# A change to a kernel

A Trainium2 kernel in Tile for eight cores. Each change is traced through the code before it is run; then its result is given, and at the end why.

## The inputs

From the reference program:

~~~python
D_MODEL = 2048
BATCH = 1
SEQ = 256
DEPTH = 1
CTX_LEN = 256
GRID_W = 64
D_CONV = D_MODEL // 2
CONV_WIDTH = 31
CONV_PAD = (CONV_WIDTH - 1) // 2
D_HGRN = D_MODEL // 2
HGRN_HEAD_DIM = 128
HGRN_HEADS = D_HGRN // HGRN_HEAD_DIM
HGRN_CHUNK = 64
D_FF = 4 * D_MODEL
N_MOD = 6
EPS = 1e-6
D_IN = 5 * D_HGRN + 2 * D_CONV + 2 * D_MODEL
kernel_name = 'hybrid_conformer_hgrn2_diffusion_block'
_drawn_inputs = setup_float32
def setup_float32(seed: int = 0) -> dict:
    key = jax.random.key(0)
    ks = jax.random.split(key, 24)
    f32 = jnp.float32
    def nrm(k, shape, scale):
        return jax.random.normal(k, shape, f32) * scale
    def gain(k, shape):
        return 1.0 + 0.05 * jax.random.normal(k, shape, f32)
    return {
        'x': nrm(ks[0], (BATCH, SEQ, D_MODEL), 1.0),
        'c': nrm(ks[1], (BATCH, D_MODEL), 1.0),
        'ctx': nrm(ks[2], (BATCH, CTX_LEN, D_MODEL), 1.0),
        'c_ctx': nrm(ks[3], (D_MODEL,), 1.0),
        'w_mod': nrm(ks[4], (DEPTH, D_MODEL, N_MOD * D_MODEL), 0.5 * D_MODEL ** -0.5),
        'b_mod': nrm(ks[5], (DEPTH, N_MOD * D_MODEL), 0.02),
        'norm_pre_mix': gain(ks[6], (DEPTH, D_MODEL)),
        'norm_post_mix': gain(ks[7], (DEPTH, D_MODEL)),
        'norm_pre_mlp': gain(ks[8], (DEPTH, D_MODEL)),
        'norm_post_mlp': gain(ks[9], (DEPTH, D_MODEL)),
        'w_in': nrm(ks[10], (DEPTH, D_MODEL, D_IN), D_MODEL ** -0.5),
        'conv_dw_w': nrm(ks[11], (DEPTH, CONV_WIDTH, D_CONV), CONV_WIDTH ** -0.5),
        'conv_dw_b': nrm(ks[12], (DEPTH, D_CONV), 0.02),
        'conv_ln_g': gain(ks[13], (DEPTH, D_CONV)),
        'conv_ln_b': nrm(ks[14], (DEPTH, D_CONV), 0.02),
        'conv_pw_w': nrm(ks[15], (DEPTH, D_CONV, D_MODEL), D_CONV ** -0.5),
        'hgrn_lb_logits': nrm(ks[16], (2, DEPTH + 1, D_HGRN), 0.5),
        'hgrn_norm_g': gain(ks[17], (DEPTH, D_HGRN)),
        'hgrn_out_w': nrm(ks[18], (DEPTH, D_HGRN, D_MODEL), D_HGRN ** -0.5),
        'w_out': nrm(ks[19], (DEPTH, D_MODEL, D_MODEL), D_MODEL ** -0.5),
        'mlp_w1': nrm(ks[20], (DEPTH, D_MODEL, D_FF), D_MODEL ** -0.5),
        'mlp_w2': nrm(ks[21], (DEPTH, D_FF, D_MODEL), D_FF ** -0.5),
    }
def setup_float32(seed=0):
    import zlib
    import numpy as np
    out = dict(_drawn_inputs(seed))
    spreads = {}
    factors = {'ctx': 5.557,
     'c_ctx': 6.981,
     'norm_pre_mix': 3.022,
     'norm_post_mix': 3.584,
     'norm_pre_mlp': 3.554,
     'norm_post_mlp': 3.82,
     'conv_dw_b': 20.792,
     'conv_ln_g': 23.655,
     'conv_ln_b': 61.48,
     'hgrn_lb_logits': 6.371,
     'hgrn_norm_g': 5.442}
    for name, (base, spread) in spreads.items():
        noise = np.random.default_rng([zlib.crc32(name.encode()), seed]).standard_normal(out[name].shape)
        drawn = base * np.exp(spread * noise) if base else spread * noise
        out[name] = __import__('jax').numpy.asarray(drawn.astype(out[name].dtype))
    for name, factor in factors.items():
        out[name] = (out[name] * factor).astype(out[name].dtype)
    return out
def setup_inputs():
    return {k: jnp.asarray(v).astype(jnp.bfloat16) for k, v in setup_float32(0).items()}
~~~

## The kernel

This version passes the check below. Parts that the changes do not touch are left out, as marked.

~~~python
import ml_dtypes
import numpy as np
from concourse import bass, mybir
BF = mybir.dt.bfloat16
F32 = mybir.dt.float32
U16 = mybir.dt.uint16
ALU = mybir.AluOpType
AF = mybir.ActivationFunctionType
ET = mybir.EngineType
GROUPS = [list(range(8))]
EPS = 1e-6
LEVELS = (1, 2, 4, 8, 16, 32, 64)
def input_shard_spec():
    return {}
def _identity():
    return np.eye(128).astype(ml_dtypes.bfloat16)
def kernel(tc, ins, outs):
    nc = tc.nc
    with tc.manual_schedule(engines={ET.PE, ET.Activation, ET.DVE, ET.SP}):
        _body(tc, nc, ins, outs[0])
def _body(tc, nc, ins, out):
    v, s, g, pe, sp = nc.vector, nc.scalar, nc.gpsimd, nc.tensor, nc.sync
# ... lines 23 to 29 left out
    ):
        def ps(name, shape=(128, 512), dt=F32, tag="p"):
            return pp.tile(list(shape), dt, name=name, tag=tag, **({} if tag == "p" else {"bufs": 1}))
        KB = 1024
        place = {}
        def region(start, *names):
            at = start
            for nm, size in names:
                place[nm] = at
                at += size
# ... lines 40 to 53 left out
        def sb(name, shape, dt=F32, **kw):
            if name in place:
                return wp.tile(list(shape), dt, name=name, offset=place[name])
            return ap.tile(list(shape), dt, name=name, **kw)
        def gather(dst, src, stream, sems=1):
            with tc.collective(replica_groups=GROUPS, shared_outs=[dst[:]], sems=sems, stream=stream) as cc:
                inc = cc.remote_dma_broadcast_einops(dst[:], src, remote_sem=cc.sems[0], repeat="R p f -> S p R f")
                cc.wait_inc(cc.sems[0], inc, acquire=[dst[:]])
        ra = sb("ra", [32, 128], BF)
        s.dma_start(out=ra[0:16, :], in_=ins["c"][0, :].rearrange("(a b) -> a b", b=128))
        s.dma_start(out=ra[16:32, :], in_=ins["c_ctx"][:].rearrange("(a b) -> a b", b=128))
        ident = sb("ident", [128, 128], BF)
        s.dma_start(out=ident[:], in_=eye[:, :])
        stacked = sb("stacked", [128, 64], BF)
        mk = sb("mk", [128, 8, 128], BF)
        sel = sb("sel", [128, 2, 32], BF)
        samef = sb("samef", [128, 128])
        xr = wp.tile([128, 4, 2048], BF, name="xr", offset=0)
        wm1 = wp.tile([128, 16, 512], BF, name="wm1", offset=16 * KB)
        wi = {}
        off = 32 * KB
        for nm, wdt in (("ff", 128), ("fb", 128), ("q", 128), ("i", 128), ("cg", 128), ("cv", 128), ("g", 128),
                        ("gc", 256), ("gh", 256)):
            wi[nm] = wp.tile([128, 16, wdt], BF, name="wi_" + nm, offset=off)
            off += 16 * wdt * 2
        wm2 = wp.tile([128, 16, 768], BF, name="wm2", offset=76 * KB)
        wm3 = wp.tile([128, 16, 256], BF, name="wm3", offset=100 * KB)
        wpw = wp.tile([128, 8, 256], BF, name="wpw", offset=108 * KB)
        wo = wp.tile([128, 8, 256], BF, name="wo", offset=112 * KB)
        wout = wp.tile([128, 2, 2048], BF, name="wout", offset=116 * KB)
        sync = mybir.DependencyInfo(mybir.DependencyClass.Sync, mybir.DependencyReason.DATA)
        chain = []
        def load(out_, in_, after=None, lag=None):
            d = sp.dma_start(out=out_, in_=in_).ins
            if after is not None:
                tc.add_manual_dep(d, after.name, sync)
            if lag is not None:
                tc.add_manual_dep(d, chain[-lag].name, sync)
            chain.append(d)
        def load_k(out_, in_, parts, between=0, after=None, **kw):
            step = out_.shape[1] // parts
            for n in range(parts):
                load(out_[:, n * step:(n + 1) * step, :], in_[:, n * step:(n + 1) * step, :],
                     after=after if n == 0 else None, **kw)
                if between:
                    fill(between)
        for t in range(2):
            load(xr[:, t, :], x[0, t * 128:t * 128 + 128, :])
        pid = sp.partition_id()
        def wmod_cols(chunk):
            return w_mod[0, :, bass.ds(pid * 256 + chunk * 2048, 256)].rearrange("(k p) n -> p k n", p=128)
        offs = {"i": 0, "ff": 1024, "fb": 2048, "q": 3072, "g": 4096}
        def load_wi(nm, parts=2, **kw):
            t = wi[nm]
            if nm in offs:
                load_k(t, w_in[0, :, bass.ds(pid * 128 + offs[nm], 128)].rearrange("(k p) n -> p k n", p=128), parts, **kw)
            elif nm in ("cv", "cg"):
                base = 5120 if nm == "cv" else 6144
                for h in range(2):
                    load(t[:, :, h * 64:(h + 1) * 64],
                         w_in[0, :, bass.ds(pid * 64 + base + h * 512, 64)].rearrange("(k p) n -> p k n", p=128),
                         lag=kw["lag"])
            else:
                base = 7168 if nm == "gc" else 9216
                load_k(t, w_in[0, :, bass.ds(pid * 256 + base, 256)].rearrange("(k p) n -> p k n", p=128), parts, **kw)
        rbm = sb("rbm", [4, 128], BF)
        rbn = sb("rbn", [16, 128], BF)
        rowed = lambda ap_: ap_.rearrange("(a b) -> a b", b=128)
        def load_mod_rows(dst, h):
            sp.dma_start(out=dst, in_=rowed(ins["b_mod"][0, bass.ds(pid * 256 + h * 2048, 256)]))
        def load_gain_rows(dst, nm):
            sp.dma_start(out=dst, in_=rowed(ins[nm][0, bass.ds(pid * 256, 256)]))
        load_mod_rows(rbm[0:2, :], 0)
        load_mod_rows(rbm[2:4, :], 1)
        load_gain_rows(rbn[0:2, :], "norm_pre_mix")
        for h in range(2):
            for kh in range(2):
                load(wm1[:, kh * 8:kh * 8 + 8, h * 256:(h + 1) * 256], wmod_cols(h)[:, kh * 8:kh * 8 + 8, :])
        rb = sb("rb", [28, 128], BF)
        v.memset(rb[:], 0.0)
        cw = ins["conv_dw_w"]
        hh, hv = bass.ds(pid * 64, 64), bass.ds(pid * 64 + 512, 64)
        small = [lambda: sp.dma_start(out=rb[23:27, :],
                                      in_=ins["hgrn_lb_logits"][:, :, bass.ds(pid * 128, 128)].rearrange("a b n -> (a b) n")),
                 lambda: sp.dma_start(out=rb[0:16, 0:64], in_=cw[0, 0:31:2, hh]),
                 lambda: sp.dma_start(out=rb[0:15, 64:128], in_=cw[0, 1:31:2, hh]),
                 lambda: sp.dma_start(out=rb[16:20, 64:128], in_=cw[0, 12:19:2, hv]),
                 lambda: sp.dma_start(out=rb[16:19, 0:64], in_=cw[0, 13:18:2, hv])]
        for n, nm in enumerate(("conv_dw_b", "conv_ln_g", "conv_ln_b")):
            small.append(lambda n=n, nm=nm: sp.dma_start(out=rb[20 + n:21 + n, 0:64], in_=ins[nm][0:1, hh]))
            small.append(lambda n=n, nm=nm: sp.dma_start(out=rb[20 + n:21 + n, 64:128], in_=ins[nm][0:1, hv]))
        small.append(lambda: sp.dma_start(out=rb[27:28, :], in_=ins["hgrn_norm_g"][0:1, bass.ds(pid * 128, 128)]))
        for h in range(4):
            small.append(lambda h=h: load_mod_rows(rbn[2 + 2 * h:4 + 2 * h, :], 2 + h))
        for n, nm in enumerate(("norm_post_mix", "norm_pre_mlp", "norm_post_mlp")):
            small.append(lambda n=n, nm=nm: load_gain_rows(rbn[10 + 2 * n:12 + 2 * n, :], nm))
        xo = sb("xo", [128, 2, 256], BF)
        for ch in range(8):
            small.append(lambda ch=ch: sp.dma_start(
                out=xo[ch * 16:(ch + 1) * 16, :, :],
                in_=x[0].rearrange("(j t) f -> t j f", j=2)[bass.ds(pid * 16, 16), :, ch * 256:(ch + 1) * 256]))
        def fill(n):
            for _ in range(min(n, len(small))):
                small.pop(0)()
        gcw = w_in[0, :, bass.ds(pid * 256 + 7168, 256)].rearrange("(k p) n -> p k n", p=128)
        load(wi["gc"][:, 0:8, :], gcw[:, 0:8, :])
        load(wi["gc"][:, 8:12, :], gcw[:, 8:12, :])
        mhalf = sb("mhalf", [128, 2])
        v.memset(mhalf[:], -0.5)
        epst = sb("epst", [128, 1])
        v.memset(epst[:], EPS)
        g8 = sb("g8", [128, 4, 2])
        v.memset(g8[:], 1.0)
        warm = sb("warm", [128, 1])
        s.activation(warm[:], epst[:], AF.Sigmoid)
        rst = sb("rst", [128, 4])
        ssq = sb("ssq", [128, 2, 4])
        dg = sb("dg", [128, 4, 128], BF)
        junk = sb("junk", [128, 256], BF)
        sqj = sb("sqj", [128, 1024], BF)
        sqd = sb("sqd", [128, 1024], BF)
        def square_sum(t):
            v.scalar_tensor_tensor(sqd[:], xr[:, t, 0:1024], 1.0, xr[:, t, 0:1024], ALU.mult, ALU.mult,
                                   accum_out=ssq[:, 0, t:t + 1])
            s.activation(sqj[:], xr[:, t, 1024:2048], AF.Square, accum_out=ssq[:, 1, t:t + 1])
        def token_scale(w):
            sl = slice(2 * w, 2 * w + 2)
            v.tensor_tensor(rst[:, sl], ssq[:, 0, sl], ssq[:, 1, sl], ALU.add)
            v.tensor_scalar(rst[:, sl], rst[:, sl], 1.0 / 2048, EPS, ALU.mult, ALU.add)
            last = g.tensor_tensor(rst[:, sl], rst[:, sl], mhalf[:, 0:2], ALU.pow)
            for t in (2 * w, 2 * w + 1):
                v.tensor_scalar(dg[:, t, :], ident[:], rst[:, t:t + 1], None, ALU.mult)
            return last.ins
        square_sum(0)
        pc = ps("pc", (128, 32), BF)
        pe.transpose(pc[:], ra[:], ident[0:32, 0:32])
        sgc_ = sb("sgc_", [128, 32])
        s.activation(sgc_[:], pc[:], AF.Sigmoid)
        identf = sb("identf", [128, 128])
        v.tensor_copy(identf[:], ident[:])
        sct = sb("sct", [128, 16, 2], BF)
        v.tensor_tensor(sct[:].rearrange("p k w -> p w k"), pc[:].rearrange("p (w k) -> p w k", w=2),
                        sgc_[:].rearrange("p (w k) -> p w k", w=2), ALU.mult)
        prm = ps("prm", (128, 6), BF)
        pe.transpose(prm[:, 0:4], rbm[:], ident[0:4, 0:4])
        pe.transpose(prm[:, 4:6], rbn[0:2, :], ident[0:2, 0:2])
        cm1 = sb("cm1", [128, 6])
        v.tensor_copy(cm1[:], prm[:])
        pm = ps("pm", (128, 2, 2, 2))
        def mod1(h):
            for b in range(2):
                for k in range(16):
                    pe.matmul(pm[:, h, b, :], lhsT=wm1[:, k, h * 256 + b * 128:h * 256 + b * 128 + 128], rhs=sct[:, k, :],
                              start=k == 0, stop=k == 15)
        square_sum(1)
        mod1(0)
        x_scaled = token_scale(0)
        def transpose_pair(w, kp, tag="p"):
            px = ps("px", tag=tag)
            for kk in range(2):
                k = kp * 2 + kk
                for t in range(2):
                    pe.matmul(px[:, kk * 256 + t * 128:kk * 256 + (t + 1) * 128],
                              lhsT=xr[:, w * 2 + t, k * 128:(k + 1) * 128], rhs=dg[:, w * 2 + t, :], start=True, stop=True)
            return px
        v.tensor_tensor(stacked[:], ident[:, 0:64], ident[:, 64:128], ALU.add)
        v.tensor_copy(mk[:, 0, :], ident[:])
        blk = [sb(f"blk{n}", [128, 128], BF) for n in range(2)]
        same_block = ident
        for n, b in enumerate(LEVELS):
            halves = same_block[:].rearrange("p (n h b) -> p n h b", h=2, b=b)
            wider = blk[n % 2]
            shape = [128, 64 // b, 2, b]
            v.tensor_tensor(wider[:].rearrange("p (n h b) -> p n h b", h=2, b=b), halves[:, :, 0:1, :].to_broadcast(shape),
                            halves[:, :, 1:2, :].to_broadcast(shape), ALU.add)
            v.tensor_tensor(mk[:, 1 + n, :], wider[:], same_block[:], ALU.subtract)
            same_block = wider
        xp = [transpose_pair(0, kp, "p" if kp < 5 else ("Zf", "Zr")[kp - 5]) for kp in range(4)]
        mod1(1)
        m1s = sb("m1s", [128, 2, 2, 2])
        v.tensor_tensor(m1s[:].rearrange("p h b w -> p (h b) w"), pm[:].rearrange("p h b w -> p (h b) w"),
                        cm1[:, 0:4].unsqueeze(2).to_broadcast([128, 4, 2]), ALU.add)
        m1_ready = v.scalar_tensor_tensor(m1s[:, 1], m1s[:, 1], 1.0, cm1[:, 4:6].unsqueeze(2).to_broadcast([128, 2, 2]),
                                          ALU.add, ALU.mult).ins
        mcol = sb("mcol", [128, 8, 8])
        xp += [transpose_pair(0, kp, "p" if kp < 5 else ("Zf", "Zr")[kp - 5]) for kp in range(4, 7)]
        gather(mcol, m1s[:].rearrange("p h b w -> p (h b w)"), "m1", sems=16)
        mc = mcol[:].rearrange("p r (h b w) -> p r h b w", h=2, b=2)
        load(wi["gc"][:, 12:16, :], gcw[:, 12:16, :], after=m1_ready)
        for t in (2, 3):
            load(xr[:, t, :], ctx[0, t % 2 * 128:t % 2 * 128 + 128, :])
            fill(3)
        load_wi("q", lag=4, between=3)
        load_wi("ff", lag=3, between=2)
        load_wi("fb", lag=3, between=2)
        for nm in ("cg", "cv", "i", "g", "gh"):
            load_wi(nm, lag=3, between=2)
        for h in range(2):
            load(wpw[h * 64:(h + 1) * 64],
                 ins["conv_pw_w"][0, h * 512:(h + 1) * 512, bass.ds(pid * 256, 256)].rearrange("(k p) n -> p k n", p=64), lag=3)
        load(wo[:], ins["hgrn_out_w"][0, :, bass.ds(pid * 256, 256)].rearrange("(k p) n -> p k n", p=128), lag=3)
        ht = sb("ht", [128, 16, 512], BF)
        def modulate_pair(px, w, kp):
            for kk in range(2):
                k = kp * 2 + kk
                sl = ht[:, k, w * 256:(w + 1) * 256]
                src_, sc_, sh_ = px[:, kk * 256:(kk + 1) * 256], mc[:, kp, 1, kk, w:w + 1], mc[:, kp, 0, kk, w:w + 1]
                if k % 2:
                    s.activation(sl, src_, AF.Identity, scale=sc_, bias=sh_)
                else:
                    v.tensor_scalar(sl, src_, sc_, sh_, ALU.mult, ALU.add)
        xp.append(transpose_pair(0, 7))
        for kp in range(8):
            modulate_pair(xp[kp], 0, kp)
        dgc = sb("dgc", [128, 20, 64], BF)
        tok = sb("tok", [128, 16])
        uh = sb("uh", [128, 4, 94], BF)
        uv = sb("uv", [128, 11, 64], BF)
        zer = sb("zer", [128, 256])
        std = sb("std", [128, 2, 128], BF)
        with tc.issue_after(x_scaled):
            g.memset(zer[:], 0.0)
            g.memset(sel[:], 0.0)
            g.memset(std[:], 0.0)
            g.memset(uh[:], 0.0)
            g.memset(uv[:], 0.0)
        class Proj:
            def __init__(self, nm, w=0, blk=0):
                self.t, self.k, self.nm, self.w, self.blk = ps("p_" + nm), 0, nm, w, blk
            def go(self, n=16):
                for k in range(self.k, self.k + n):
                    rhs = ht[:, k, self.w * 256:(self.w + 1) * 256]
                    pe.matmul(self.t[:, 0:256], lhsT=wi[self.nm][:, k, self.blk * 128:(self.blk + 1) * 128], rhs=rhs,
                              start=k == 0, stop=k == 15)
                self.k += n
                return self.t[:, 0:256]
        gate = {nm: sb("gate_" + nm, [128, 2, 256], BF) for nm in ("gc", "gh")}
        def gates(nm, pieces):
            both = [Proj(nm, blk=b) for b in range(2)]
            for _ in range(pieces):
                for b in range(2):
                    both[b].go(16 // pieces)
            for b in range(2):
                s.activation(gate[nm][:, b, :], both[b].t[:, 0:256], AF.Sigmoid)
        square_sum(2)
        square_sum(3)
        token_scale(1)
        v.tensor_reduce(tok[:], ident[:].rearrange("p (c t) -> p t c", t=16), mybir.AxisListType.X, ALU.add)
        for h in range(2):
            v.tensor_copy(sel[:, h, h * 16:h * 16 + 16], tok[:])
# ... lines 304 to 310 left out
        pr = ps("pr", (128, 28), BF)
        pe.transpose(pr[:], rb[:], ident[0:28, 0:28])
        cols = sb("cols", [128, 28])
        v.tensor_copy(cols[:], pr[:])
# ... lines 315 to 319 left out
        s.activation(lb[:], lbd[:], AF.Sigmoid)
        v.tensor_scalar(olb[:], lb[:], -1.0, 1.0, ALU.mult, ALU.add)
        g.tensor_tensor(dgc[:], stacked[:].unsqueeze(1).to_broadcast([128, 20, 64]),
                        cols[:, 0:20].unsqueeze(2).to_broadcast([128, 20, 64]), ALU.mult)
# ... lines 324 to 329 left out
        def context_keys(d, pf):
            nm = ("ff", "fb")[d]
            sg = sb(f"sg_{nm}1", [128, 256])
            s.activation(sg[:], pf, AF.Sigmoid)
            fc = sb(f"fc{d}", [128, 256])
            ec = sb(f"ec{d}", [128, 256])
            kc = sb(f"kc{d}", [128, 256])
            src = sg[:][:, rev] if d == 0 else sg[:]
            g.tensor_scalar(fc[:], src, olb[:, d:d + 1], lb[:, d:d + 1], ALU.mult, ALU.add)
            g.tensor_scalar(kc[:], fc[:], -1.0, 1.0, ALU.mult, ALU.add)
            def finish():
                v.memset(ec[:, 0:1], 1.0)
                v.tensor_tensor_scan(ec[:, 1:256], fc[:, 0:255], zer[:, 0:255], 1.0, ALU.mult, ALU.add)
                o_ = kst[:, d, :][:, rev] if d == 0 else kst[:, d, :]
                v.scalar_tensor_tensor(o_, kc[:], 1.0, ec[:], ALU.mult, ALU.mult)
            return finish
        rev = slice(None, None, -1)
        Tf = sb("Tf", [128, 2, 256])
        Tr = sb("Tr", [128, 2, 256])
        Zf = ps("Zf", (128, 2, 256), tag="Zf")
        Zr = ps("Zr", (128, 2, 256), tag="Zr")
        for d, nm in enumerate(("ff", "fb")):
            sg = sb(f"sg_{nm}0", [128, 256])
            s.activation(sg[:], Proj(nm).go(), AF.Sigmoid)
            v.tensor_scalar(Tf[:, d, :], sg[:], olb[:, d:d + 1], lb[:, d:d + 1], ALU.mult, ALU.add)
            v.tensor_scalar(Tr[:, 1 - d, :], sg[:][:, rev], olb[:, d:d + 1], lb[:, d:d + 1], ALU.mult, ALU.add)
            zq, tq = (Zf, Tf) if d == 0 else (Zr, Tr)
            zk, tk = (Zr, Tr) if d == 0 else (Zf, Tf)
            v.scalar_tensor_tensor(zq[:, 0, :], q[:] if d == 0 else q[:][:, rev], 1.0, tq[:, 0, :], ALU.mult, ALU.mult)
            v.tensor_scalar(zk[:, 1, :], tk[:, 1, :], -1.0, 1.0, ALU.mult, ALU.add)
            if d == 0:
                context_keys(0, Proj("ff", w=1).go())()
        Ts = [(Tf, Tr)]
        for li in range(7):
            pair = []
            for z, prev in zip("fr", Ts[-1]):
                tn = sb(f"T{z}{2 << li}", [128, 2, 128 >> li])
                tv = prev[:].rearrange("p c (n h) -> p c n h", h=2)
                (g if li else v).tensor_tensor(tn[:], tv[:, :, :, 0], tv[:, :, :, 1], ALU.mult)
                pair.append(tn)
            Ts.append(tuple(pair))
        XY = [sb(f"XY{n}", [128, 2, 256], BF) for n in range(10)]
        sto = sb("sto", [128, 2, 128], BF)
        def level(li):
            B = (LEVELS + (128,))[li]
# ... lines 375 to 386 left out
        def scores(n):
            t = ps("sc", (128, 2, 128))
            for sj in range(2):
                tj = 1 - sj if n == 8 else sj
                pe.matmul(t[:, sj, :], lhsT=XY[n][:, 1, sj * 128:(sj + 1) * 128], rhs=XY[n][:, 0, tj * 128:(tj + 1) * 128],
                          start=True, stop=True)
            if n == 8:
                v.tensor_copy(sto[:], t[:])
            else:
                m = mk[:, n, :].bitcast(U16).unsqueeze(1).to_broadcast([128, 2, 128])
                v.copy_predicated(std[:], m, t[:])
        kk_ = sb("kk_", [128, 256])
        def diagonal():
            g.tensor_tensor(kk_[:], Tf[:, 0, :], Tf[:, 1, :], ALU.add)
            g.tensor_scalar(XY[0][:, 1, :], kk_[:], -1.0, 2.0, ALU.mult, ALU.add)
            g.tensor_copy(XY[0][:, 0, :], q[:])
        def conv_inputs(cvs, scg):
            g.tensor_tensor(uh[0:64, :, 15:79], cvs[0:64].rearrange("p (r c) -> p r c", c=64),
                            scg[0:64, :].rearrange("p (r c) -> p r c", c=64), ALU.mult)
            g.tensor_copy(uh[64:128, :, 14:78], uh[0:64, :, 15:79])
            g.tensor_tensor(uv[64:128, 3:7, :], cvs[64:128].rearrange("p (r c) -> p r c", c=64),
                            scg[64:128, :].rearrange("p (r c) -> p r c", c=64), ALU.mult)
            last = g.tensor_copy(uv[0:64, 2:6, :], uv[64:128, 3:7, :])
            with tc.issue_after(last.ins):
                diagonal()
        vt = sb("vt", [128, 4, 128], BF)
        class Values:
            def __init__(self, h):
                self.h, self.t = h, ps("pv", (128, 2, 128))
            def go(self, t):
                for k in range(16):
                    pe.matmul(self.t[:, t, :], lhsT=ht[:, k, (self.h * 2 + t) * 128:(self.h * 2 + t + 1) * 128],
                              rhs=wi["i"][:, k, :], start=k == 0, stop=k == 15)
            def out(self):
                s.copy(vt[:, self.h * 2:self.h * 2 + 2, :], self.t[:])
# ... lines 422 to 434 left out
        conv_inputs(cvs, scg)
        pfbc_ = Proj("fb", w=1)
        pfbc_.go(8)
        scores(3)
# ... lines 439 to 450 left out
        level(6)
        finish_b = context_keys(1, pfbc)
        scores(7)
        for k in range(8, 16):
            pe.matmul(pch[0:64, 0:256], lhsT=dgc[:, k, :], rhs=uh[:, :, 2 * k:2 * k + 64], start=False, stop=k == 15)
        for k in range(4):
            pe.matmul(pcw[64:128, 0:256], lhsT=dgc[:, 16 + k, :], rhs=uv[:, 2 * k:2 * k + 4, :], start=k == 0, stop=k == 3)
        us = sb("us", [128, 256], BF)
        level(7)
        s.activation(us[64:128], pcw[64:128, 0:256], AF.Identity, bias=cols[64:128, 20:21])
        v.tensor_scalar(us[0:64], pch[0:64, 0:256], cols[0:64, 20:21], None, ALU.add)
        s.copy(XY[9][:, 0, :], Zf[:, 0, :])
        s.copy(XY[9][:, 1, :], Zr[:, 0, :][:, rev])
        scores(8)
        va.go(1)
        put = ps("put", (128, 2, 128), BF, tag="Zf")
        bst = sb("bst", [128, 2, 6])
        for tj in range(2):
            pe.transpose(put[:, tj, :], us[:, tj * 128:(tj + 1) * 128], ident[:])
        for tj in range(2):
            b_sent = v.bn_stats(bst[:, tj, :], put[:, tj, :]).ins
        bsa = sb("bsa", [128, 8, 12])
        gather(bsa, bst[:].rearrange("p a b -> p (a b)"), "u")
        load(wm2[:, 0:4, 0:256], wmod_cols(2)[:, 0:4, :], lag=4)
        load_k(wm2[:, 4:16, 0:256], wmod_cols(2)[:, 4:16, :], 3, after=b_sent, lag=4)
        def load_wout(n, after=None):
            load(wout[:, :, n * 512:(n + 1) * 512],
                 ins["w_out"][0, bass.ds(pid * 256, 256), n * 512:(n + 1) * 512].rearrange("(k p) n -> p k n", p=128),
                 lag=4, after=after)
        for n in range(3):
            load_wout(n)
        finish_b()
        va.out()
        mv = sb("mv", [128, 2, 2])
        lrs = sb("lrs", [128, 2])
        un = sb("un", [128, 2, 128], BF)
        bsc = sb("bsc", [128, 2, 8, 6])
        v.tensor_copy(bsc[:].rearrange("p t r f -> p r t f"), bsa[:].rearrange("p r (t f) -> p r t f", t=2))
        for tj in range(2):
            v.bn_aggr(mv[:, tj, :], bsc[:, tj].rearrange("p r f -> p (r f)"))
        v.tensor_scalar(lrs[:], mv[:, :, 1], EPS, None, ALU.add)
        g.tensor_tensor(lrs[:], lrs[:], mhalf[:, 0:2], ALU.pow)
        vb = Values(1)
        vb.go(0)
        vb.go(1)
        vb.out()
        scores(0)
        pk = ps("pk", (128, 2, 2, 128), BF)
        for d in range(2):
            for t in range(2):
                pe.transpose(pk[:, d, t, :], kst[:, d, t * 128:(t + 1) * 128], ident[:])
        kt_ = sb("kt_", [128, 2, 2, 128], BF)
        s.copy(kt_[:], pk[:])
        pg_ = Proj("g")
        pg_.go(4)
        pst = ps("pst", (128, 2, 128))
        for d in range(2):
            for t in range(2):
                pe.matmul(pst[:, d, :], lhsT=kt_[:, d, t, :], rhs=vt[:, 2 + t, :], start=t == 0, stop=t == 1)
        st0 = sb("st0", [128, 2, 128], BF)
        s.copy(st0[:], pst[:])
        pg_.go(4)
        for tj in range(2):
            v.tensor_scalar(un[:, tj, :], put[:, tj, :], mv[:, tj, 0:1], lrs[:, tj:tj + 1], ALU.subtract, ALU.mult)
        pun = ps("pun", (128, 256), BF)
        for tj in range(2):
            pe.transpose(pun[:, tj * 128:(tj + 1) * 128], un[:, tj, :], ident[:])
        po = ps("po", (128, 2, 128), tag="Zr")
        for tj in range(2):
# ... lines 520 to 527 left out
        s.activation(zsg[:], pun[:], AF.Sigmoid, scale=cols[:, 21:22], bias=cols[:, 22:23])
        v.tensor_scalar(zl[:], pun[:], cols[:, 21:22], cols[:, 22:23], ALU.mult, ALU.add)
        oss = sb("oss", [128, 2])
        ors = sb("ors", [128, 2])
        on = sb("on", [128, 2, 128], BF)
        for tj in range(2):
            s.activation(junk[:, 0:128], po[:, tj, :], AF.Square, accum_out=oss[:, tj:tj + 1])
        v.tensor_scalar(ors[:], oss[:], 1.0 / 128, EPS, ALU.mult, ALU.add)
        v.scalar_tensor_tensor(zs[:], zl[:], 1.0, zsg[:], ALU.mult, ALU.mult)
        za = sb("za", [128, 8, 256], BF)
# ... lines 538 to 542 left out
        v.tensor_tensor(on[:], po[:], ors[:].unsqueeze(2).to_broadcast([128, 2, 128]), ALU.mult)
        gg = sb("gg", [128, 256])
        v.scalar_tensor_tensor(gg[:], pg, cols[:, 27:28], sgg[:], ALU.mult, ALU.mult)
        def gh_block(t, j, b, ks=range(16)):
            for k in ks:
                pe.matmul(t[:, b, :], lhsT=wi["gh"][:, k, b * 128:(b + 1) * 128], rhs=ht[:, k, j * 128:(j + 1) * 128],
                          start=k == 0, stop=k == 15)
        def gh_out(t, j):
            s.activation(gate["gh"][:, :, j * 128:(j + 1) * 128], t[:], AF.Sigmoid)
        pgh = ps("pgh", (128, 2, 128))
        gh_block(pgh, 0, 0)
        pot = ps("pot", (128, 256), BF)
        for tj in range(2):
            pe.transpose(pot[:, tj * 128:(tj + 1) * 128], on[:, tj, :], ident[:])
        os_ = sb("os_", [128, 256], BF)
        o_sent = v.tensor_tensor(os_[:], pot[:], gg[:], ALU.mult).ins
        oa = sb("oa", [128, 8, 256], BF)
        gather(oa, os_[:], "o")
        load_wout(3, after=o_sent)
        load_k(wm2[:, :, 256:512], wmod_cols(3), 4, lag=4)
        load_k(wm2[:, :, 512:768], wmod_cols(4), 4, lag=4)
        gh_block(pgh, 0, 1)
        gh_out(pgh, 0)
        w1 = wp.tile([128, 16, 1024], BF, name="w1", offset=0)
        w1_parts = [(f, k) for f in range(4) for k in range(0, 16, 4)]
        def load_w1(lo, hi, after=None):
            for f, k in w1_parts[lo:hi]:
                load(w1[:, k:k + 4, f * 256:(f + 1) * 256],
                     ins["mlp_w1"][0, k * 128:(k + 4) * 128, bass.ds(pid * 1024 + f * 256, 256)].rearrange(
                         "(k p) n -> p k n", p=128), lag=4, after=after)
                after = None
        prn = ps("prn", (128, 16), BF)
        pe.transpose(prn[:], rbn[:], ident[0:16, 0:16])
        cm = sb("cm", [128, 16])
        v.tensor_copy(cm[:], prn[:])
        v.tensor_scalar(cm[:, 6:8], prn[:, 6:8], 1.0, None, ALU.add)
        v.tensor_copy(g8[:, 0, :], cm[:, 10:12])
        v.tensor_copy(g8[:, 2:4, :], cm[:, 12:16].rearrange("p (a b) -> p a b", b=2))
        m2c = sb("m2c", [128, 4, 2])
        vec = {}
        m2_sent = []
        def mod2_columns(w, c0, n, steps={}):
            t = ps("pm2", (128, 2 * n))
            for f in range(2 * n):
                for k in range(16):
                    pe.matmul(t[:, f:f + 1], lhsT=w[:, k, f * 128:(f + 1) * 128], rhs=sct[:, k, 0:1], start=k == 0, stop=k == 15)
                if f in steps:
                    steps[f]()
            mine = m2c[:, c0:c0 + n, :]
            v.tensor_tensor(mine.rearrange("p a b -> p (a b)"), t[:], cm[:, 2 + 2 * c0:2 + 2 * (c0 + n)], ALU.add)
            m2_sent.append(v.tensor_tensor(mine, mine, g8[:, c0:c0 + n, :], ALU.mult).ins)
            every = sb(f"m2a{c0}", [128, 8, 2 * n])
            gather(every, mine.rearrange("p a b -> p (a b)"), f"m2{c0}")
            return every
        def mod2_wide(every, c0, n):
            wide = sb(f"wide{c0}", [128, 2 * n, 8, 16])
            g.tensor_copy(wide[:], every[:].rearrange("p r a -> p a r").unsqueeze(3).to_broadcast([128, 2 * n, 8, 16]))
            return wide
        def mod2_rows(wide, c0, n):
            for a in range(n):
                t = ps("pvec", (128, 256))
                for b in range(2):
                    pe.matmul(t[:, b * 128:(b + 1) * 128], lhsT=wide[:, 2 * a + b].rearrange("p r q -> p (r q)"), rhs=identf[:],
                              start=True, stop=True)
                vec[c0 + a] = sb(f"vec{c0 + a}", [128, 256])
                v.tensor_copy(vec[c0 + a][:], t[:])
        m2a = mod2_columns(wm2[:, :, 0:256], 0, 1)
        t1 = sb("t1", [128, 2, 2, 128])
        t2 = sb("t2", [128, 2, 2, 128])
        mt = sb("mt", [128, 2, 256], BF)
        def outproj(w, src, nm, j, b, dst):
            js = slice(j * 128, j * 128 + 128)
            t = ps("yo", (128, 128))
            for r in range(8):
                pe.matmul(t[:], lhsT=w[:, r, b * 128:(b + 1) * 128], rhs=src[:, r, js], start=r == 0, stop=r == 7)
            v.tensor_tensor(dst[:, j, b], t[:], gate[nm][:, b, js], ALU.mult)
        def merged(j, b):
            outproj(wo, oa, "gh", j, b, t2)
            v.tensor_tensor(mt[:, b, j * 128:j * 128 + 128], t2[:, j, b], t1[:, j, b], ALU.add)
        class Block:
            def __init__(self, lhs, w, kn, n, ys, step=None):
                self.ys, self.n = ys, n
                self.parts = 2 if n == 3 or kn == 2 or step is not None else 1
                wdt = 512 // self.parts
                self.t = []
                for h in range(self.parts):
                    if h and step is not None:
                        step()
                    t = ps("py", (128, wdt))
                    for k in range(kn):
                        pe.matmul(t[:], lhsT=lhs(k), rhs=w[:, k, n * 512 + h * wdt:n * 512 + (h + 1) * wdt],
                                  start=k == 0, stop=k == kn - 1)
                    self.t.append(t)
            def out(self, act, both=False):
                c = self.n * 512
                if both:
                    return [s.copy(self.ys[:, c + h * 256:c + h * 256 + 256], self.t[h][:]) for h in range(2)][1].ins
                if self.parts == 2:
                    s.copy(self.ys[:, c:c + 256], self.t[0][:])
                    return v.tensor_copy(self.ys[:, c + 256:c + 512], self.t[1][:]).ins
                return (s.copy if act else v.tensor_copy)(self.ys[:, c:c + 512], self.t[0][:]).ins
        def scatter(j, ys, name):
            yr = sb(f"yr{j}", [128, 2048], BF)
            with tc.collective(replica_groups=GROUPS, shared_outs=[yr[:]], sems=1, stream=f"{name}{j}") as cc:
                inc = cc.remote_dma_broadcast_einops(yr[:], ys[:], remote_sem=cc.sems[0],
                                                     rearrange="R (S q) f -> S (R q) f", sizes=dict(S=8, R=8))
                cc.wait_inc(cc.sems[0], inc, acquire=[yr[:]])
            return yr
        halves = {}
        def scatter_part(j, ys, lo, hi):
            if lo == 0:
                halves[j] = sb(f"yz{j}", [128, 2048], BF)
            yr = halves[j][:, lo:hi]
            with tc.collective(replica_groups=GROUPS, shared_outs=[yr], sems=1, stream=f"zh{j}{lo}") as cc:
                inc = cc.remote_dma_broadcast_einops(yr, ys[:, lo:hi], remote_sem=cc.sems[0],
                                                     rearrange="R (S q) f -> S (R q) f", sizes=dict(S=8, R=8))
                cc.wait_inc(cc.sems[0], inc, acquire=[yr])
            return halves[j]
        def reduce(yr):
            t = ps("pred", (128, 256))
            for c in range(4):
                for h in range(2):
                    at_ = 2 * c + h
                    pe.matmul(t[c * 32:(c + 1) * 32, :], lhsT=sel[:, h, :], rhs=yr[:, at_ * 256:(at_ + 1) * 256],
                              start=h == 0, stop=h == 1, tile_position=(0, c * 32))
            return t
        def row_std(ss, name):
            t = ps("pss", (128, 1))
            pe.matmul(t[:], lhsT=samef[:], rhs=ss[:], start=True, stop=True)
            r = sb("r" + name, [128, 1])
            s.activation(r[:], t[:], AF.Sqrt, scale=1.0 / 2048, bias=epst[:])
            return r
        def row_rstd(ss, name):
            r = row_std(ss, name)
            v.reciprocal(r[:], r[:])
            return r
        marker = sb("marker", [1, 1], BF)
        def heat(n):
            t = ps("heat", tag="Zf")
            for _ in range(n):
                pe.matmul(t[:], lhsT=ident[:], rhs=wout[:, 0, 0:512], start=True, stop=True)
        class Mid:
            def __init__(self, j, yr):
                self.j, self.yr = j, yr
            def a(self):
                j = self.j
                t = reduce(self.yr)
                self.ss = sb(f"ssa{j}", [128, 1])
                s.activation(junk[:], t[:], AF.Square, accum_out=self.ss[:])
                self.yg = sb(f"yg{j}", [128, 256])
                v.tensor_tensor(self.yg[:], t[:], vec[0][:], ALU.mult)
            def b(self):
                j = self.j
                r = row_rstd(self.ss, f"a{j}")
                self.x1 = sb(f"x1{j}", [128, 256])
                v.scalar_tensor_tensor(self.x1[:], self.yg[:], r[:], xo[:, j, :], ALU.mult, ALU.add)
                self.ss = sb(f"ssb{j}", [128, 1])
                s.activation(junk[:], self.x1[:], AF.Square, accum_out=self.ss[:])
            def c(self):
                self.c1()
                self.c2()
            def c1(self):
                self.r2 = row_std(self.ss, f"b{self.j}")
            def c2(self):
                j, r = self.j, self.r2
                v.reciprocal(r[:], r[:])
                self.h2b = sb(f"h2b{j}", [128, 256], BF)
                v.tensor_scalar(self.h2b[:], self.x1[:], r[:], None, ALU.mult)
            def d(self):
                j = self.j
                ph = ps("ph", (128, 2, 128), BF)
                for b in range(2):
                    pe.transpose(ph[:, b, :], self.h2b[:, b * 128:(b + 1) * 128], ident[:])
                scaled = sb(f"h2{j}", [128, 2, 8, 16])
                hs_ = sb(f"hs{j}", [128, 256], BF)
                col = lambda a: m2b[:, :, 2 * a:2 * a + 2].rearrange("p r b -> p b r").unsqueeze(3).to_broadcast([128, 2, 8, 16])
                v.tensor_tensor(scaled[:], ph[:].rearrange("p b (r q) -> p b r q", q=16), col(1), ALU.mult)
                sent = v.tensor_tensor(hs_[:].rearrange("p (b r q) -> p b r q", b=2, q=16), scaled[:], col(0), ALU.add)
                self.ha = sb(f"ha{j}", [128, 8, 256], BF)
                gather(self.ha, hs_[:], f"h{j}")
                if j == 0:
                    return g.tensor_copy(marker[:], hs_[0:1, 0:1]).ins
                return sent.ins
        ysend = [sb(f"ym{j}", [128, 2048], BF) for j in range(2)]
        wout_block = lambda j, n: Block(lambda k: mt[:, k, j * 128:(j + 1) * 128], wout, 2, n, ysend[j])
        conv_block = lambda j, b: outproj(wpw, za, "gc", j, b, t1)
        for b in range(2):
            conv_block(0, b)
# ... lines 731 to 736 left out
        load_w1(0, 5, after=y_sent)
# ... lines 738 to 745 left out
        def merge_rest():
            for b in range(2):
                merged(1, b)
# ... lines 749 to 751 left out
        load_w1(5, 7, after=m2_sent[-1])
# ... lines 753 to 760 left out
        load_w1(7, 15, after=y_sent)
        w2 = wp.tile([128, 8, 2048], BF, name="w2", offset=32 * KB)
        def load_w2(n, after=None):
            for k in range(0, 8, 2):
                load(w2[:, k:k + 2, n * 512:(n + 1) * 512],
                     ins["mlp_w2"][0, bass.ds(pid * 1024 + k * 128, 256), n * 512:(n + 1) * 512].rearrange(
                         "(k p) n -> p k n", p=128), lag=4, after=after)
                after = None
        at = [sb(f"at{j}", [128, 8, 128], BF) for j in range(2)]
        class Up:
            def __init__(self, m, fp, cut=()):
                self.m, self.fp = m, fp
                edges = [0, *cut, 16]
                one = None if cut else ps("pa", (128, 2, 128))
                self.ts = [one] if one is not None else [ps("pa", (128, 1, 128)) for _ in range(2)]
                self.todo = [[(f, k) for f in range(2) for k in range(lo, hi)] for lo, hi in zip(edges, edges[1:])]
            def go(self, passes=None, steps={}):
                m, fp = self.m, self.fp
                hv_ = m.ha[:].rearrange("p s (b ch q) -> p b ch s q", b=2, ch=8)
                passes = len(self.todo) if passes is None else passes
                order, self.todo = sum(self.todo[:passes], []), self.todo[passes:]
                for n, (f, k) in enumerate(order):
                    t = self.ts[0][:, f, :] if len(self.ts) == 1 else self.ts[f][:, 0, :]
                    pe.matmul(t, lhsT=w1[:, k, (fp * 2 + f) * 128:(fp * 2 + f + 1) * 128], rhs=hv_[:, k % 2, k // 2],
                              start=k == 0, stop=k == 15)
                    if n % 4 == 3 and n // 4 in steps:
                        steps[n // 4]()
                if self.todo:
                    return self
                at_ = fp * 2
                for t in self.ts:
                    w = 2 // len(self.ts)
                    rl = sb("rl", [128, w, 128])
                    s.activation(rl[:], t[:], AF.Relu)
                    v.scalar_tensor_tensor(at[m.j][:, at_:at_ + w, :], t[:], 0.0, rl[:], ALU.max, ALU.mult)
                    at_ += w
        sent = []
        Up(m0, 0).go(steps={5: m1.a, 7: m1.b})
        Up(m0, 1, (8, 12)).go(steps={4: m1.c, 6: lambda: sent.append(m1.d())})
        load_w1(15, 16, after=sent[0])
        for n in range(3):
            load_w2(n)
        load_k(wm3, wmod_cols(5), 4, lag=4)
        load_w2(3)
        Up(m0, 2).go()
        last = Up(m0, 3, (8, 12)).go(2)
        Up(m1, 0).go()
        last.go()
        for n in range(1, 4):
            Up(m1, n).go()
        class Tail:
            def __init__(self, m, yr):
                self.m, self.yr = m, yr
            def a(self):
                j = self.m.j
                t = reduce(self.yr)
                self.ss = sb(f"ssc{j}", [128, 1])
                s.activation(junk[:], t[:], AF.Square, accum_out=self.ss[:])
                self.yg = sb(f"y2g{j}", [128, 256])
                v.tensor_tensor(self.yg[:], t[:], vec[3][:], ALU.mult)
            def b(self, parts):
                j = self.m.j
                r = row_rstd(self.ss, f"c{j}")
                x2 = sb(f"x2{j}", [128, 256], BF)
                v.scalar_tensor_tensor(x2[:], self.yg[:], r[:], self.m.x1[:], ALU.mult, ALU.add)
                self.fa = []
                n = 128 // parts
                for p in range(parts):
                    fa = wp.tile([128, 8 // parts, 256], BF, name=f"fa{j}{p}", offset=place[f"fa{j}"] + p * 4 * KB // parts)
                    with tc.collective(replica_groups=GROUPS, shared_outs=[fa[:]], sems=1, stream=f"f{j}{p}") as cc:
                        inc = cc.remote_dma_broadcast_einops(fa[:], x2[p * n:(p + 1) * n, :], remote_sem=cc.sems[0],
                                                             repeat="R (c q) f -> S (R q) c f", sizes=dict(c=8 // parts))
                        cc.wait_inc(cc.sems[0], inc, acquire=[fa[:]])
                    self.fa.append(fa)
            def c(self, after=None):
                j = self.m.j
                n = 2048 // len(self.fa)
                for p, fa in enumerate(self.fa):
                    d = sp.dma_start(out=out[0, j * 128:(j + 1) * 128, p * n:(p + 1) * n], in_=fa[:].rearrange("p c f -> p (c f)")).ins
                    if after is not None:
                        tc.add_manual_dep(d, after.name, sync)
        y2 = [sb(f"ys{j}", [128, 2048], BF) for j in range(2)]
        w2_block = lambda j, n, step=None: Block(lambda k: at[j][:, k, :], w2, 8, n, y2[j], step).out(n % 2)
        w2_block(0, 0)
        w2_block(0, 1)
# ... lines 846 to 852 left out
        t0.a()
        w2_block(1, 1, lambda: t0.b(1))
        t1_ = Tail(m1, None)
        scatter_part(1, y2[1], 0, 1024)
        w2_block(1, 2)
# ... lines 858 to 865 left out
~~~

## The check

Each version is built for the chip and then run in the instruction-level simulator with its race detector on. The run must end, and the outputs must be finite and agree with the reference within bounds. A version can fail by a data race, a semaphore race, a deadlock, NaN or inf, wrong values, a read of memory that it has not written, or a refusal by the build. The simulator fills memory that was never written with NaN and refuses most reads of bytes that still belong to an earlier tile. Tile gives a tile its slot at its first write; tiles of one tag take their slots in the order in which the code first writes them, while other ready work may be reordered; a deadlock over slots is found when the kernel is built. The race detector takes semaphore waits and drains, with what follows from them, as order. Queue order serves between TensorE's matmuls and transposes, except in the row-tile case below; on another engine it does not order a compute instruction's write after an earlier compute instruction's read, whatever the distance. It also counts as data races, when nothing orders them, two engines on one PSUM bank and 32-partition quadrant, reads included; two matmuls from different row tiles of one tiling mode into one bank and quadrant; and two Pool instructions in which different Q7 cores both read or both write the same 16 partitions, the cores being counted from each operand's start partition. A wait on an engine's compute instruction covers its earlier compute instructions. Most reads of SBUF or PSUM bytes last written under another tensor's name are refused, padding included.

## Change 1, to the kernel above

~~~diff
--- before.py
+++ after.py
@@ -119,12 +119,12 @@
         rbm = sb("rbm", [4, 128], BF)
         rbn = sb("rbn", [16, 128], BF)
         rowed = lambda ap_: ap_.rearrange("(a b) -> a b", b=128)
-        def load_mod_rows(dst, h):
-            sp.dma_start(out=dst, in_=rowed(ins["b_mod"][0, bass.ds(pid * 256 + h * 2048, 256)]))
+        def load_mod_rows(dst, lo, hi):
+            src = ins["b_mod"][0, :].rearrange("(h n) -> h n", n=2048)[lo:hi, bass.ds(pid * 256, 256)]
+            sp.dma_start(out=dst.rearrange("(h a) b -> h a b", a=2), in_=src.rearrange("h (a b) -> h a b", b=128))
         def load_gain_rows(dst, nm):
             sp.dma_start(out=dst, in_=rowed(ins[nm][0, bass.ds(pid * 256, 256)]))
-        load_mod_rows(rbm[0:2, :], 0)
-        load_mod_rows(rbm[2:4, :], 1)
+        load_mod_rows(rbm[:, :], 0, 2)
         load_gain_rows(rbn[0:2, :], "norm_pre_mix")
         for h in range(2):
             for kh in range(2):
@@ -140,11 +140,11 @@
                  lambda: sp.dma_start(out=rb[16:20, 64:128], in_=cw[0, 12:19:2, hv]),
                  lambda: sp.dma_start(out=rb[16:19, 0:64], in_=cw[0, 13:18:2, hv])]
         for n, nm in enumerate(("conv_dw_b", "conv_ln_g", "conv_ln_b")):
-            small.append(lambda n=n, nm=nm: sp.dma_start(out=rb[20 + n:21 + n, 0:64], in_=ins[nm][0:1, hh]))
-            small.append(lambda n=n, nm=nm: sp.dma_start(out=rb[20 + n:21 + n, 64:128], in_=ins[nm][0:1, hv]))
+            small.append(lambda n=n, nm=nm: sp.dma_start(
+                out=rb[20 + n:21 + n, :].rearrange("o (h c) -> o h c", h=2),
+                in_=ins[nm][0:1, :].rearrange("o (h c) -> o h c", h=2)[:, :, bass.ds(pid * 64, 64)]))
         small.append(lambda: sp.dma_start(out=rb[27:28, :], in_=ins["hgrn_norm_g"][0:1, bass.ds(pid * 128, 128)]))
-        for h in range(4):
-            small.append(lambda h=h: load_mod_rows(rbn[2 + 2 * h:4 + 2 * h, :], 2 + h))
+        small.append(lambda: load_mod_rows(rbn[2:10, :], 2, 6))
         for n, nm in enumerate(("norm_post_mix", "norm_pre_mlp", "norm_post_mlp")):
             small.append(lambda n=n, nm=nm: load_gain_rows(rbn[10 + 2 * n:12 + 2 * n, :], nm))
         xo = sb("xo", [128, 2, 256], BF)
@@ -242,15 +242,16 @@
         load(wi["gc"][:, 12:16, :], gcw[:, 12:16, :], after=m1_ready)
         for t in (2, 3):
             load(xr[:, t, :], ctx[0, t % 2 * 128:t % 2 * 128 + 128, :])
-            fill(3)
-        load_wi("q", lag=4, between=3)
-        load_wi("ff", lag=3, between=2)
-        load_wi("fb", lag=3, between=2)
+            fill(2)
+        load_wi("q", lag=4, between=1)
+        load_wi("ff", lag=3, between=1)
+        load_wi("fb", lag=3, between=1)
         for nm in ("cg", "cv", "i", "g", "gh"):
-            load_wi(nm, lag=3, between=2)
+            load_wi(nm, lag=3, between=1)
         for h in range(2):
             load(wpw[h * 64:(h + 1) * 64],
                  ins["conv_pw_w"][0, h * 512:(h + 1) * 512, bass.ds(pid * 256, 256)].rearrange("(k p) n -> p k n", p=64), lag=3)
+        fill(2)
         load(wo[:], ins["hgrn_out_w"][0, :, bass.ds(pid * 256, 256)].rearrange("(k p) n -> p k n", p=128), lag=3)
         ht = sb("ht", [128, 16, 512], BF)
         def modulate_pair(px, w, kp):
@@ -479,6 +480,7 @@
                  lag=4, after=after)
         for n in range(3):
             load_wout(n)
+            fill(3)
         finish_b()
         va.out()
         mv = sb("mv", [128, 2, 2])
@@ -798,10 +800,9 @@
         Up(m0, 0).go(steps={5: m1.a, 7: m1.b})
         Up(m0, 1, (8, 12)).go(steps={4: m1.c, 6: lambda: sent.append(m1.d())})
         load_w1(15, 16, after=sent[0])
-        for n in range(3):
+        for n in range(4):
             load_w2(n)
         load_k(wm3, wmod_cols(5), 4, lag=4)
-        load_w2(3)
         Up(m0, 2).go()
         last = Up(m0, 3, (8, 12)).go(2)
         Up(m1, 0).go()
~~~

### Trace

1. The hunks, in order.
- `load_mod_rows(dst, lo, hi)`: one DMA now covers several 2048-wide chunks of `b_mod`. The destination is viewed as `(h a) b -> h a b` with a=2, the source as `h (a b) -> h a b`.
- Two calls on `rbm` become one over `rbm[:, :]`.
- `conv_dw_b`, `conv_ln_g` and `conv_ln_b`: two half-row DMAs become one, the row split as `o (h c) -> o h c`.
- Four `rbn` loads become one, into `rbn[2:10, :]`.
- `fill` and `between` counts shrink; `fill(2)` is added before `wo`, and `fill(3)` after each of three `load_wout`.
- `load_w2(3)` moves ahead of the `wm3` load.
No PSUM bank, pool tag, collective or explicit semaphore changes.

2. Does the shorter `small` list still empty before its readers? It holds 1 + 4 tap entries, 3 conv vectors, 1 norm gain, 1 mod entry, 3 gains and 8 `xo` pieces, which is 21. The old list held 5 + 6 + 1 + 4 + 3 + 8 = 27.
Pops: `fill(2)` for t = 2 and 3 gives 4. `q`, `ff` and `fb`, two parts each with `between=1`, give 6, 8 and 10. `cg` and `cv` take the `elif` branch, which uses only `kw["lag"]`, so they pop none. `i`, `g` and `gh` give 12, 14 and 16. `fill(2)` gives 18. The first `fill(3)` gives 21, and the next two find the list empty because of `min(n, len(small))`.

3. Are the pops early enough for each buffer? Entries 0 to 8 write `rb`; all are out by the tenth pop, before `pe.transpose(pr[:], rb[:], ...)`. Entries 9 to 12 write `rbn`; they are out within the `i` and `g` loads, before `pe.transpose(prn[:], rbn[:], ...)`. Entries 13 to 20 write `xo`, first read by the printed `xo[:, j, :]` in `Mid.b`, far below `load_wout`. Every reader is traced after its writer, so Tile can place its waits. Counting opens no hole.

4. Can the delayed `xo` pieces block SP? They follow `load_wout(0)`, and the preceding `wm2` loads wait for `after=b_sent`, the second `bn_stats`. Nothing that leads to `b_sent` reads `xo`; its inputs are the conv columns and the projections, loaded earlier. No cycle appears.

5. The conv-vector rows. The destination `rb[20 + n:21 + n, :]` is one partition; splitting its 128 elements gives h step 64 and c step 1, all along the row. The source takes `[:, :, bass.ds(pid * 64, 64)]` of halves of 512, so half 0 starts at pid*64 and half 1 at 512 + pid*64, the same elements as `hh` and `hv`. With pid = 7 the last element is 512 + 511 = 1023. Shapes agree at [1, 2, 64], and the preceding `v.memset(rb[:], 0.0)` is a tracked write. This hunk holds.

6. The `w2` order. `w2` lies at 32 KB to 64 KB and `wm3` at 100 KB to 108 KB, so they share no bytes. `load_w2(3)` writes columns 1536 to 2047 of `w2`, and `lag=4` only makes it wait on older DMAs of `chain`. Issuing it earlier leaves both buffers written ahead of their printed users. The lines that hold some users of `wm3` are left out, but the swapped loads stay in one place in the program, before `Up(m0, 2)`.

7. The merged `b_mod` source. `b_mod[0, :]` as `(h n)` with n=2048 gives six rows. `[0:2, pid*256:+256]` then split gives [2, 2, 128] with steps 2048, 128, 1. Row h, half a is element h*2048 + pid*256 + a*128, which matches the former two calls. For `rbn`, rows 2 to 5 match the former loop over h = 0..3 with `2 + h`. The values chosen are right.

8. The merged `b_mod` destination. `rbm` is [4, 128], one row per partition. `dst.rearrange("(h a) b -> h a b", a=2)` makes dim 0 step two rows with count 2, dim 1 step one row with count 2, and dim 2 run over 128 elements. Is a partition step in dim 1 legal for an SBUF side of a DMA? The Trainium skill, "DMA: Bandwidth & Descriptors", states that the DGE takes the partition from dim 0 only and applies later steps inside that partition's row, so such a pattern builds and runs but puts data into unrelated SBUF bytes. It exempts a destination walked through a DGE shape register; here pid supplies only a source offset and the shape is fixed.

9. Could the dims fold into a plain 4-row pattern? On the destination alone, 1 row by 2 equals the h step. On the source h steps 2048 while two a steps cover 256, so the pair cannot merge together and the transfer needs the three-dim form. No printed line folds it.

10. Following that addressing for `rbm`: h = 0, a = 0 lands in row 0; h = 0, a = 1 lands in the same partition, 128 elements on, past the 256-byte row that `rbm` owns; h = 1 repeats this. Half of the rows never receive bytes. `pe.transpose(prm[:, 0:4], rbm[:], ident[0:4, 0:4])` reads all four, and no memset covers `rbm`. `rbn[2:10, :]` has the same fault: four of its eight rows stay unwritten until `prn` reads all 16.

11. Weighing. Steps 2 to 7 turn up no fault. Step 8 is the one deciding place, and it is met first, at `rbm`, before any gather. The forecast is an access outside the tile and a read of unwritten rows at the `prm` transpose, on every schedule. Two doubts stay: a builder may refuse the pattern outright, or a simulator may index flatly over partitions, where the four rows would come out right and the version would pass.

Verdict before the run: it reads memory that it has not written, or goes out of bounds (chance of passing: 38 in 100).

### Result

The version read memory that it had not written, or went out of bounds.

~~~text
concourse.bass_interp.WorkerFailure: Worker process crashed during simulation: 1 (exit code 1), 2 (exit code 1), 3 (exit code 1), 4 (exit code 1), 6 (exit code 1), 7 (exit code 1), 8 (exit code 1)
Worker 1 raised ValueError: rbm_134: access pattern [[256, 2], [1, 256]] at element offset 0, with 2-byte elements, spans bytes [0, 512) of each partition, counted from the tensor's first byte there, but the tensor's bytes there are [0, 256). On trn2 a run past the end does not wrap into the next partition: it lands on whatever is allocated after the tensor in the same one. Keep the access inside the tensor, or allocate one tensor that covers the whole range
(The other workers' errors are in this exception's `raised`, and on stderr.)
~~~

## Trying a fix

Steps 8 and 10 found it: the message's `[[256, 2], [1, 256]]` on `rbm` is `h` stepping two partitions and `a` folded into the run, 512 bytes against 256. A repair must take every partition from dim 0; one strided DMA per `a` inside `load_mod_rows` also mends `rbn[2:10, :]`.

~~~diff
--- before.py
+++ after.py
@@ -121,6 +121,7 @@
         rowed = lambda ap_: ap_.rearrange("(a b) -> a b", b=128)
         def load_mod_rows(dst, lo, hi):
-            src = ins["b_mod"][0, :].rearrange("(h n) -> h n", n=2048)[lo:hi, bass.ds(pid * 256, 256)]
-            sp.dma_start(out=dst.rearrange("(h a) b -> h a b", a=2), in_=src.rearrange("h (a b) -> h a b", b=128))
+            rows = ins["b_mod"][0, :].rearrange("(h n) -> h n", n=2048)
+            for a in range(2):
+                sp.dma_start(out=dst[a:2 * (hi - lo):2, :], in_=rows[lo:hi, bass.ds(pid * 256 + a * 128, 128)])
         def load_gain_rows(dst, nm):
             sp.dma_start(out=dst, in_=rowed(ins[nm][0, bass.ds(pid * 256, 256)]))
~~~

Each DMA now has dim 0 over rows a, a + 2 and so on, and 128 elements within the row, so both calls fill every row and stay in 256 bytes. The list `small` keeps 21 entries, and the `rbn` load takes two DMAs instead of four. The risks are a refusal of the partition step of two, or a fault in the conv-vector rows or the delayed `xo` pieces that the crash hid; both look smaller than the chance of success. Chance of passing: 82 in 100.

The patched version passed the check.

The run confirms that a partition step of two in dim 0 is accepted and that all outputs are right; the patched version was not run on a chip. The patch cures the fault at `rbm` and in `rbn[2:10, :]`. It gives up part of the change: `rbm` takes two DMAs, as in the first kernel, and `rbn` two, not one. No run tested the conv-vector rows, the later `fill` calls or the moved `load_w2(3)` alone.

## Why change 1 failed

The deciding rule is stated by the message and by the Trainium skill's page "DMA: Bandwidth & Descriptors": a run past a row's end stays in its partition and does not wrap into the next. Before the change each call wrote two whole adjacent rows, as in `load_mod_rows(rbm[0:2, :], 0)`, with dim 0 stepping one row.

A run on the chip would not be safe either: that page reports such patterns, measured on trn2, as building, running and touching whatever lies after the tensor.

The trace in hindsight. Step 8 decided it, and step 10 followed the addressing past the row. Step 9 is false in "the transfer needs the three-dim form": a and b merge on both sides, leaving two dims, as the message's pattern shows for the destination. Step 4 is false in "the preceding `wm2` loads wait for `after=b_sent`": of the four, the load of `wm2[:, 0:4, 0:256]` has no `after`, and `load_k` gives it only to its first part. It is also too wide in "They follow `load_wout(0)`": by the count of step 2, five of the eight `xo` pieces, entries 13 to 17, go out before the load of `wo`, and only the last three follow `load_wout(0)`. The absence of a cycle still follows. Step 3 is false in placing all of entries 9 to 12 within the `i` and `g` loads: by the count of step 2, entry 9 is the tenth pop and goes out with `fb`, which is earlier, so its conclusion stands.

The first result settles both doubts of step 11: the build accepted the pattern and the simulator does not index flatly. It stopped at the access itself, before any `prm` transpose. The second instance named, `rbn[2:10, :]`, was not reached in that run; the patched version keeps that call but splits it inside `load_mod_rows` into one DMA per `a`.

To carry over. When several row loads are merged into one DMA, write out the SBUF side's steps and check that only dim 0 moves between partitions, unless the destination is walked through a DGE shape register, and that each later run ends within the tile's row, here 256 bytes.
